# A change to a kernel

A Trainium2 kernel in Tile. Each change is traced through the code before it is run; then its result is given, and at the end why.

## The inputs

From the reference program:

~~~python
D_MODEL = 1024
BATCH = 1
SEQ = 256
DEPTH = 1
D_MIX = D_MODEL
D_MLSTM = D_MIX // 2
D_DIFF = D_MIX - D_MLSTM
ML_HEADS = 4
ML_HD = D_MLSTM // ML_HEADS
CONV_W = 4
CHUNK = 128
DA_HEADS = 4
DA_VD = D_DIFF // DA_HEADS
DA_QD = DA_VD // 2
Q_BLOCK = 128
REL_BUCKETS = 32
REL_MAX_DIST = 128
N_GROUPS = 4
EXP_PER_GROUP = 8
N_EXPERTS = N_GROUPS * EXP_PER_GROUP
TOP_K_FINE = 2
D_FF_EXP = 512
EPS = 1e-6
SUBLN_EPS = 1e-5
IN_COLS = 3 * D_MLSTM + 3 * D_DIFF
kernel_name = 'hybrid_mlstm_diffattn_hmoe'
_drawn_inputs = setup_inputs
def setup_inputs(seed: int = 0) -> dict:
    key = jax.random.key(seed)
    ks = jax.random.split(key, 32)
    f32 = jnp.float32
    def nrm(k, shape, sc):
        return jax.random.normal(k, shape, f32) * sc
    L = DEPTH
    b_i = nrm(ks[7], (L, ML_HEADS), 0.1)
    b_f = jnp.linspace(3.0, 6.0, ML_HEADS, dtype=f32)[None, :] + nrm(ks[8], (L, ML_HEADS), 0.01)
    return {
        'x': nrm(ks[0], (BATCH, SEQ, D_MODEL), 1.0),
        'w_in': nrm(ks[1], (L, D_MODEL, IN_COLS), D_MODEL ** -0.5),
        'conv_w': nrm(ks[2], (L, CONV_W, D_MLSTM), CONV_W ** -0.5),
        'conv_b': nrm(ks[3], (L, D_MLSTM), 0.01),
        'w_mq': nrm(ks[4], (L, ML_HEADS, ML_HD, ML_HD), ML_HD ** -0.5),
        'w_mk': nrm(ks[5], (L, ML_HEADS, ML_HD, ML_HD), ML_HD ** -0.5),
        'w_mgate': nrm(ks[6], (L, 3 * D_MLSTM, 2 * ML_HEADS), 0.1 * (3 * D_MLSTM) ** -0.5),
        'b_mgate': jnp.concatenate([b_i, b_f], axis=-1),
        'm_norm_g': 1.0 + nrm(ks[9], (L, D_MLSTM), 0.02),
        'm_skip': 1.0 + nrm(ks[10], (L, D_MLSTM), 0.02),
        'lambda_qk': nrm(ks[11], (L, 4, DA_QD), 0.1),
        'da_norm_g': 1.0 + nrm(ks[12], (L, DA_VD), 0.02),
        'rel_bias': nrm(ks[13], (REL_BUCKETS, DA_HEADS), 0.2),
        'w_out': nrm(ks[14], (L, D_MIX, D_MODEL), D_MIX ** -0.5),
        'norm1_g': 1.0 + nrm(ks[15], (L, D_MODEL), 0.02),
        'norm2_g': 1.0 + nrm(ks[16], (L, D_MODEL), 0.02),
        'w_rg': nrm(ks[17], (L, D_MODEL, N_GROUPS), D_MODEL ** -0.5),
        'b_rg': nrm(ks[18], (L, N_GROUPS), 0.01),
        'w_re': nrm(ks[19], (L, D_MODEL, N_GROUPS, EXP_PER_GROUP), D_MODEL ** -0.5),
        'b_re': nrm(ks[20], (L, N_GROUPS, EXP_PER_GROUP), 0.01),
        'w_eg': nrm(ks[21], (L, N_EXPERTS, D_MODEL, D_FF_EXP), D_MODEL ** -0.5),
        'w_eu': nrm(ks[22], (L, N_EXPERTS, D_MODEL, D_FF_EXP), D_MODEL ** -0.5),
        'w_ed': nrm(ks[23], (L, N_EXPERTS, D_FF_EXP, D_MODEL), D_FF_EXP ** -0.5),
        'normf_g': 1.0 + nrm(ks[24], (D_MODEL,), 0.02),
    }
def setup_inputs(seed=0):
    import zlib
    import numpy as np
    out = dict(_drawn_inputs(seed))
    spreads = {}
    factors = {'conv_b': 3.477,
     'm_norm_g': 13.716,
     'm_skip': 27.27,
     'da_norm_g': 11.427,
     'b_rg': 15.374,
     'b_re': 20.548,
     'normf_g': 8.111,
     'norm2_g': 5.242}
    for name, (base, spread) in spreads.items():
        noise = np.random.default_rng([zlib.crc32(name.encode()), seed]).standard_normal(out[name].shape)
        drawn = base * np.exp(spread * noise) if base else spread * noise
        out[name] = __import__('jax').numpy.asarray(drawn.astype(out[name].dtype))
    for name, factor in factors.items():
        out[name] = (out[name] * factor).astype(out[name].dtype)
    return out
~~~

## The kernel

This version passes the check below. Parts that the changes do not touch are left out, as marked.

~~~python
import math
from contextlib import ExitStack
import numpy as np
import concourse.bass as bass
import concourse.tile as tile
from concourse import mybir
from concourse._compat import with_exitstack
F32 = mybir.dt.float32
BF16 = mybir.dt.bfloat16
F32R = mybir.dt.float32r
I32 = mybir.dt.int32
U32 = mybir.dt.uint32
AF = mybir.ActivationFunctionType
OP = mybir.AluOpType
AX = mybir.AxisListType
P = 128
S = 256
NT = 2
D = 1024
KD = 8
H = 4
NE = 32
NR = 36
NG = 4
EPG = 8
FF = 512
CAP = 64
NEG = -1.0e30
BIG = 1.0e4
EPS = 1e-6
SUB_EPS = 1e-5
LAM_INIT = 0.2
SET_EXP_LN = "natural_log_exp_and_others"
NWA, NWB, NWZ = 6, 11, 4
NPJ = 4
NST = 4
NWARM, NW1, NW2, NW3 = 11, 4, 14, 4
NL = 3
A_ID, A_COL, A_N = 0, 128, 128 + 45
R_CW, R_CB, R_MN, R_MS, R_DA, R_N1, R_N2 = 0, 16, 20, 24, 28, 29, 37
B_TRI, B_ONE, B_IO, B_IG, B_WR, B_RB, B_N2, B_NF, B_N = 0, 128, 256, 320, 352, 640, 676, 684, 812
M_WQ, M_WK, M_WG, M_SEL, M_BG, M_BKT, M_REL, M_LAM, M_MASK, M_N = 0, 512, 1024, 1408, 1444, 1445, 1829, 1833, 2089, 2345
def packed(i):
# ... lines 44 to 53 left out
    b[:, B_ONE:B_ONE + P] = 1.0
    b[:, B_IO:B_IO + CAP] = np.arange(CAP)
    b[:, B_IG:B_IG + NE] = np.arange(NE) // EPG
    wr = b[:, B_WR:B_WR + KD * NR].reshape(P, KD, NR)
    wr[:, :, :NG] = i["w_rg"].reshape(KD, P, NG).transpose(1, 0, 2)
    wr[:, :, NG:] = i["w_re"].reshape(KD, P, NE).transpose(1, 0, 2)
    b[:, B_RB:B_RB + NG] = i["b_rg"].reshape(1, NG)
    b[:, B_RB + NG:B_RB + NR] = i["b_re"].reshape(1, NE)
    b[:, B_N2:B_N2 + KD] = i["norm2_g"].reshape(P, KD)
    b[:KD, B_NF:B_NF + P] = i["normf_g"].reshape(KD, P)
    m = np.zeros((P, M_N), np.float32)
    m[:, M_MASK:M_MASK + P] = np.where(p[:, None] <= p[None, :], 0.0, NEG)
# ... lines 66 to 68 left out
    for j in range(8):
        m[j::32, M_SEL + (j if j < 4 else 28 + j)] = 1.0
    m[0:4, M_BG], m[32:36, M_BG] = i["b_mgate"].reshape(8)[0:4], i["b_mgate"].reshape(8)[4:8]
    n = 255 - np.arange(384)
# ... lines 73 to 76 left out
    for j in range(384):
        m[bkt[j] if n[j] >= 0 else 32, M_BKT + j] = 8.0 if n[j] >= 0 else NEG
    m[:32, M_REL:M_REL + H] = i["rel_bias"]
    m[32, M_REL:M_REL + H] = 1.0
    m[:, M_LAM:M_LAM + 256] = i["lambda_qk"].reshape(1, 256)
    return {"pack_a": a, "pack_b": b, "pack_m": m}
@with_exitstack
def kernel_body(ctx: ExitStack, tc: tile.TileContext,
                       x, w_in, w_out, w_eg, w_eu, w_ed, pack_a, pack_b, pack_m, out, dbg=None):
    nc = tc.nc
    V, A, G, T, SY = nc.vector, nc.scalar, nc.gpsimd, nc.tensor, nc.sync
    PS = bass.MemoryType.PSUM
    def dap(t, off, ap):
        return bass.AP(tensor=t.tensor, offset=t.offset + off, ap=ap)
    cp = ctx.enter_context(tc.tile_pool(name="cp", bufs=1, side="left"))
    wa = ctx.enter_context(tc.tile_pool(name="wa", bufs=NWA, side="left"))
    dr = ctx.enter_context(tc.tile_pool(name="dr", bufs=1, space=bass.MemoryType.DRAM))
    bx = ExitStack()
    p1, p2, p3, p4 = (bx.enter_context(tc.tile_pool(name=f"p{i}", bufs=1, side="left")) for i in range(1, 5))
    bj, bz = ExitStack(), ExitStack()
    psj = bj.enter_context(tc.tile_pool(name="psj", bufs=1, space=PS, side="left"))
    pz = bz.enter_context(tc.tile_pool(name="pz", bufs=1, side="right"))
    py = bz.enter_context(tc.tile_pool(name="py", bufs=1, side="right"))
    ps = bz.enter_context(tc.tile_pool(name="ps", bufs=1, space=PS, side="right"))
    A.preload_act_table_set(SET_EXP_LN)
    warm = cp.tile([P, P], BF16, name="warm")
    V.memset(warm, 0.0)
    ca = cp.tile([P, A_N], F32, name="ca")
    cb = cp.tile([P, B_N], F32, name="cb")
    cm = p1.tile([P, M_MASK], F32, name="cm")
    mask = p2.tile([P, S], F32, name="mask")
    xs = p4.tile([P, NT, D], F32, name="xs")
# ... lines 109 to 114 left out
    def col(i):
        return ca[:, A_COL + i:A_COL + i + 1]
    def pj():
        return psj.tile([P, 512], F32, name="pj", tag="pj", bufs=NPJ)
    def pm():
        return ps.tile([P, 512], F32, name="pm", tag="pm", bufs=8 - NPJ)
    def t4(shape, dt=F32, name="t4"):
        return p1.tile(shape, dt, name=name, tag="t4", bufs=2)
    behind = [None]
    def rstd_of(ss, n, scale, eps):
        v = cp.tile([P, n], F32, name="rs_v", tag="rs_v", bufs=4)
        r = cp.tile([P, n], F32, name="rs_r", tag="rs_r", bufs=4)
        y = cp.tile([P, n], F32, name="rs_y", tag="rs_y", bufs=4)
        o = cp.tile([P, n], F32, name="rs_o", tag="rs_o", bufs=6)
        V.tensor_scalar(v, ss, scale, eps, op0=OP.mult, op1=OP.add)
        A.activation(r, v, AF.Ln)
        behind[0] = A.activation(r, r, AF.Exp, scale=-0.5)
        V.scalar_tensor_tensor(y, r, -1.0, r, op0=OP.mult, op1=OP.mult)
        V.tensor_scalar(r, r, 0.5, None, op0=OP.mult)
        V.tensor_tensor(y, y, v, op=OP.mult)
        V.scalar_tensor_tensor(o, y, 3.0, r, op0=OP.add, op1=OP.mult)
        return o
    def row_of(c, pool, name):
        p_ = pm()
        for t in range(NT):
            T.matmul(p_[:, t * P:(t + 1) * P], c[:, t:t + 1].to_broadcast([P, P]), ident, start=True, stop=True)
        r = pool.tile([P, S], F32, name=name)
        V.tensor_copy(r, p_[:, :S])
        return r
    def w_half():
        return wa.tile([P, 4, 512], F32, name="w", tag="w")
    def keep_warm(n, pw, after=None):
        wide = warm[:, None, :].to_broadcast([P, 4, P])
        for _ in range(n):
            if after is None:
                T.matmul(pw, warm, wide, start=True, stop=True)
            else:
                with tc.issue_after(after.ins):
                    after = T.matmul(pw, warm, wide, start=True, stop=True)
    keep_warm(NWARM, pm())
    NIN = 3 * D
    blocks = {}
    def load_block(c0, pieces=1):
        hs = []
        for hf in range(2):
            w = w_half()
            n = 4 // pieces
            for i in range(pieces):
                SY.dma_start(w[:, i * n:(i + 1) * n],
                             dap(w_in, (4 * hf + i * n) * P * NIN + c0, [[NIN, P], [P * NIN, n], [1, 512]]))
            hs.append(w)
        blocks[c0] = hs
    load_block(0, 2)
    SY.dma_start(cm, pack_m[:, :M_MASK])
# ... lines 169 to 171 left out
    hH = p3.tile([P, KD, S], F32R, name="hH")
    hL = p3.tile([P, KD, S], F32R, name="hL")
    ss1 = p4.tile([P, NT], F32, name="ss1")
    def split(raw):
        wh = pz.tile([P, 512], F32R, name="wh", tag="wh", bufs=NST)
        wl = pz.tile([P, 512], F32R, name="wl", tag="wl", bufs=NST)
        with tc.high_priority():
            A.activation(wh, raw, AF.Copy)
            V.tensor_tensor(wl, raw, wh.bitcast(F32), op=OP.subtract)
        return wh, wl
    def x_T(k2):
        pt = pm()
        for t in range(NT):
            for j in range(2):
                k = 2 * k2 + j
                T.transpose(pt[:, j * S + t * P:j * S + (t + 1) * P], xs[:, t, k * P:(k + 1) * P], ident)
        for j in range(2):
            k = 2 * k2 + j
            A.activation(hH[:, k], pt[:, j * S:(j + 1) * S], AF.Copy, scale=col(R_N1 + k))
            V.scalar_tensor_tensor(hL[:, k], pt[:, j * S:(j + 1) * S], col(R_N1 + k), hH[:, k].bitcast(F32),
                                   op0=OP.mult, op1=OP.subtract)
    def proj_T(c0):
        o = [pj() for _ in range(2)]
        for k2 in range(4):
            if c0 == 0:
                x_T(k2)
            for k in (2 * k2, 2 * k2 + 1):
                wh, wl = split(blocks[c0][k // 4][:, k % 4])
                for m in range(4):
                    om = o[m // 2][:, (m % 2) * S:(m % 2 + 1) * S]
                    cs = slice(m * P, (m + 1) * P)
                    T.matmul(om, wh[:, cs], hH[:, k], start=(k == 0 and m % 2 == 0), stop=False,
                             skip_group_check=True)
                    T.matmul(om, wh[:, cs], hL[:, k], start=False, stop=False, skip_group_check=True)
                    T.matmul(om, wl[:, cs], hH[:, k], start=False, stop=(k == KD - 1), skip_group_check=True)
        return [o[m // 2][:, (m % 2) * S:(m % 2 + 1) * S] for m in range(4)]
    def proj_tok(c0):
        o = [pj() for _ in range(NT)]
        for k in range(KD):
            wh, wl = split(blocks[c0][k // 4][:, k % 4])
            for t in range(NT):
                ts = slice(t * P, (t + 1) * P)
                T.matmul(o[t], hH[:, k, ts], wh, start=(k == 0), stop=False)
                T.matmul(o[t], hL[:, k, ts], wh, start=False, stop=False)
                T.matmul(o[t], hH[:, k, ts], wl, start=False, stop=(k == KD - 1))
        return o
    cpad = t4([P, H, S + 3], name="cpad")
    V.memset(cpad[:, :, 0:3], 0.0)
    cT = py.tile([P, H, S], F32, name="cT", tag="cT")
    o = proj_T(0)
    load_block(1536)
    for t in range(NT):
        A.activation(t4([P, D], name="sq"), xs[:, t], AF.Square, accum_out=ss1[:, t:t + 1])
    r1 = rstd_of(ss1, NT, 1.0 / D, EPS)
    R1 = row_of(r1, py, "R1")
    with tc.high_priority():
        pt = pm()
        T.matmul(pt[:H, :384], cm[:33, M_REL:M_REL + H], cm[:33, M_BKT:M_BKT + 384], start=True, stop=True)
        brow = p1.tile([H, 384], F32, name="brow")
        V.tensor_copy(brow, pt[:H, :384])
        bdr = dr.tile([H, P, 384], F32, name="bdr")
        SY.dma_start(bdr, brow[:, None, :].to_broadcast([H, P, 384]))
        bt = p2.tile([P, H, S], F32, name="bt")
# ... lines 235 to 242 left out
    for h2 in range(2):
        hs = slice(2 * h2, 2 * h2 + 2)
        A.activation(sg[:, hs], cT[:, hs], AF.Exp, scale=-1.0)
        A.activation(sg[:, hs], sg[:, hs], AF.Ln, bias=1.0)
# ... lines 247 to 249 left out
    ld = p4.tile([P, 2], F32, name="ld")
    lp = p1.tile([P, 2, 64], F32, name="lp")
# ... lines 252 to 254 left out
    nlam = p4.tile([P, 1], F32, name="nlam")
    V.tensor_tensor(nlam, ld[:, 1:2], ld[:, 0:1], op=OP.subtract)
    V.tensor_scalar(nlam, nlam, -LAM_INIT, None, op0=OP.add)
    va = p2.tile([P, NT, H, P + 1], F32, name="va")
# ... lines 259 to 263 left out
    qk = p2.tile([P, H, 2, S], F32, name="qk")
    qT, kT = qk[:, :, 0], qk[:, :, 1]
    for h in range(H):
        pq = pm()
        T.matmul(pq[:, :S], cm[:, M_WQ + h * P:M_WQ + (h + 1) * P], cT[:, h], start=True, stop=True)
        T.matmul(pq[:, S:], cm[:, M_WK + h * P:M_WK + (h + 1) * P], cT[:, h], start=True, stop=True)
        (V.tensor_copy if h % 2 else A.copy)(qk[:, h], pq.rearrange("p (i s) -> p i s", i=2))
    vT = t4([P, H, S], name="vT")
    for h2 in range(2):
# ... lines 273 to 283 left out
    gp = p1.tile([P, S], F32, name="gp")
# ... lines 285 to 287 left out
    def gt(name):
        return p1.tile([4, S], F32, name=name)
    gi, gf, ga, bb, mm = (gt(n) for n in ("gi", "gf", "ga", "bb", "mm"))
    lf, ones_r = ga, one[:4, 0:1].to_broadcast([4, S])
    nm = p2.tile([4, S], F32, name="nm")
# ... lines 293 to 295 left out
    A.activation(ga, ga, AF.Exp, scale=-1.0)
    A.activation(ga, ga, AF.Ln, bias=1.0)
    V.scalar_tensor_tensor(lf, gf, 0.0, ga, op0=OP.min, op1=OP.subtract)
    aa = p1.tile([4, 2, S], F32, name="aa")
# ... lines 300 to 308 left out
    ac = p4.tile([P, 2, NT, H], F32, name="ac")
    V.tensor_copy(ac, pt[:, :16].rearrange("p (i t h) -> p i t h", i=2, t=NT))
    enm = p4.tile([P, NT, H], F32, name="enm")
    A.activation(enm, ac[:, 1], AF.Exp, scale=-1.0)
    qdT = p2.tile([P, H, S], F32, name="qdT")
    kdT = p2.tile([P, H, S], F32, name="kdT")
    o = proj_T(1536)
    load_block(2560)
    for h in range(H):
        V.tensor_tensor(qdT[:, h], o[h], R1, op=OP.mult)
    o = proj_T(2048)
    load_block(1024)
    for h in range(H):
        V.tensor_tensor(kdT[:, h], o[h], R1, op=OP.mult)
    vd = p3.tile([P, NT, 512], F32, name="vd")
    o = proj_tok(2560)
    wo = []
    for j in range(2):
        for kk in (1, 0):
            w = w_half()
            SY.dma_start(w, dap(w_out, kk * 4 * P * D + j * 512, [[D, P], [P * D, 4], [1, 512]]))
            wo.append(w)
    for t in range(NT):
        A.activation(vd[:, t], o[t], AF.Copy, scale=r1[:, t:t + 1])
    hn = py.tile([P, NT, H, P + 1], F32, name="hn", tag="hn")
    st6 = p4.tile([P, H, NT, 6], F32, name="st6")
    mv = p4.tile([P, H, NT, 2], F32, name="mv")
    r_h = p4.tile([P, H, NT], F32, name="r_h")
    v_h = p4.tile([P, H, NT], F32, name="v_h")
    Es = []
    for h in range(H):
        pM = pm()
        T.matmul(pM[:, :S], ident[:4, h:h + 1].to_broadcast([4, P]), nm, start=True, stop=True)
        E = p2.tile([P, S + P], F32, name="E", tag="E", bufs=H)
        V.scalar_tensor_tensor(E[:, :S], pM[:, :S], ac[:, 0, 0, h:h + 1], mask, op0=OP.add, op1=OP.add)
        V.scalar_tensor_tensor(E[:, S:], pM[:, P:S], ac[:, 0, 1, h:h + 1], mask[:, :P], op0=OP.add, op1=OP.add)
        A.activation(E, E, AF.Exp)
        Es.append(E)
    yH = pz.tile([P, KD, S], F32R, name="yH")
    yL = pz.tile([P, KD, S], F32R, name="yL")
    tq = (slice(0, P), slice(P, P + S))
    mx = p4.tile([P, H, 2, NT], F32, name="mx")
    sm_ = p4.tile([P, H, 2, NT], F32, name="sm_")
    sr = p4.tile([P, H, 2, NT], F32, name="sr")
    ls = []
    for h in range(H):
        l = p4.tile([P, 2, S + P], F32, name="l", tag="l", bufs=H)
        ls.append(l)
        pq = [pm(), pm()]
        for t in range(NT):
            for c in range(2):
                cs = slice(c * 64, (c + 1) * 64)
                T.matmul(pq[c][:, tq[t]], qdT[cs, h, t * P:(t + 1) * P], kdT[cs, h, :(t + 1) * P],
                         start=True, stop=True)
        for t in range(NT):
# ... lines 364 to 372 left out
        V.reciprocal(sr[:, h], sm_[:, h])
        V.scalar_tensor_tensor(sr[:, h, 1], sm_[:, h, 0], nlam, sr[:, h, 1], op0=OP.mult, op1=OP.mult)
        for t in range(NT):
            V.scalar_tensor_tensor(l[:, 0, tq[t]], l[:, 1, tq[t]], sr[:, h, 1, t:t + 1], l[:, 0, tq[t]],
                                   op0=OP.mult, op1=OP.add)
    sd = p4.tile([P, H, NT], F32, name="sd")
    pos = []
    for h in range(H):
        pT = pm()
        for i in range(3):
            T.transpose(pT[:, i * P:(i + 1) * P], ls[h][:, 0, i * P:(i + 1) * P], ident)
        aT = ls[h][:, 1]
        A.activation(aT, pT[:, :S + P], AF.Copy)
        if h % 2 == 0:
            po2_ = pm()
        po = po2_[:, (h % 2) * S:(h % 2 + 1) * S]
        pos.append(po)
        vs = slice(h * P, (h + 1) * P)
        T.matmul(po[:, :P], aT[:, :P], vd[:, 0, vs], start=True, stop=True)
        T.matmul(po[:, P:S], aT[:, P:S], vd[:, 0, vs], start=True, stop=False)
        T.matmul(po[:, P:S], aT[:, S:], vd[:, 1, vs], start=False, stop=True)
        for t in range(NT):
            A.activation(p4.tile([P, P], F32, name="sq2", tag="sq2", bufs=2), po[:, t * P:(t + 1) * P], AF.Square,
                         accum_out=sd[:, h, t:t + 1])
    yd = [None] * H
    for h2 in range(2):
        hs = slice(2 * h2, 2 * h2 + 2)
        V.tensor_tensor(sd[:, hs], sd[:, hs], sr[:, hs, 0], op=OP.mult)
        V.tensor_tensor(sd[:, hs], sd[:, hs], sr[:, hs, 0], op=OP.mult)
# ... lines 402 to 404 left out
        for h in (2 * h2, 2 * h2 + 1):
            yd[h] = ls[h][:, 0, :S]
            for t in range(NT):
                V.tensor_scalar(yd[h][:, t * P:(t + 1) * P], pos[h][:, t * P:(t + 1) * P],
                                r_d[:, 2 * (h % 2) + t:2 * (h % 2) + t + 1], 1.0 - LAM_INIT, op0=OP.mult, op1=OP.mult)
    for h2 in range(2):
        pt = pm()
        for h in (2 * h2, 2 * h2 + 1):
            q = (h % 2) * S
            for t in range(NT):
                T.transpose(pt[:, q + t * P:q + (t + 1) * P], yd[h][:, t * P:(t + 1) * P], ident)
        hs = slice(H + 2 * h2, H + 2 * h2 + 2)
        pt = pt.rearrange("p (h s) -> p h s", h=2)
        A.activation(yH[:, hs], pt, AF.Copy, scale=col(R_DA))
# ... lines 419 to 424 left out
    for h in range(H):
        W = Es[h]
        pv = pj()[:, :NT * (P + 1)].rearrange("p (t d) -> p t d", t=NT)
        T.matmul(pv[:, 0], W[:, :P], va[:, 0, h], start=True, stop=True)
        T.matmul(pv[:, 1], W[:, P:S], va[:, 0, h], start=True, stop=False)
        T.matmul(pv[:, 1], W[:, S:], va[:, 1, h], start=False, stop=True)
        (V.tensor_copy if h % 2 else A.copy)(hn[:, :, h], pv)
        for t in range(NT):
            V.bn_stats(st6[:, h, t], hn[:, t, h, :P])
# ... lines 434 to 440 left out
    s_h = rstd_of(v_h.rearrange("p h t -> p (h t)"), H * NT, 1.0, EPS).rearrange("p (h t) -> p h t", h=H)
    V.tensor_tensor(s_h, s_h, r_h, op=OP.mult)
    for h in range(H):
        for t in range(NT):
            V.tensor_scalar(hn[:, t, h, :P], hn[:, t, h, :P], mv[:, h, t, 0:1], s_h[:, h, t:t + 1],
                            op0=OP.subtract, op1=OP.mult)
    o = proj_T(1024)
    zs = py.tile([P, H, S], F32, name="zs", tag="zs")
    for h in range(H):
        V.tensor_tensor(zs[:, h], o[h], R1, op=OP.mult)
    for h2 in range(2):
        hs = slice(2 * h2, 2 * h2 + 2)
        A.activation(zs[:, hs], zs[:, hs], AF.Exp, scale=-1.0)
        A.activation(zs[:, hs], zs[:, hs], AF.Ln, bias=1.0)
        A.activation(zs[:, hs], zs[:, hs], AF.Exp, scale=-1.0)
    for h in range(H):
# ... lines 457 to 459 left out
        tm = py.tile([P, S], F32, name="tm", tag="tm", bufs=2)
# ... lines 461 to 466 left out
    pacc = ctx.enter_context(tc.tile_pool(name="pacc", bufs=1, space=PS, side="left", reuse_waits="tile"))
    acc = [[pacc.tile([P, 512], F32, name=f"acc{j}{t}") for t in range(NT)] for j in range(2)]
    for j in range(2):
        for t in range(NT):
            T.matmul(acc[j][t], ident, xs[:, t, j * 512:(j + 1) * 512], start=True, stop=False, skip_group_check=True)
    bx.close()
    wbs = [ctx.enter_context(tc.tile_pool(name=f"wb{i}", bufs=1, side="left", reuse_waits="tile"))
           for i in range(NWB)]
    xc = ctx.enter_context(tc.tile_pool(name="xc", bufs=1, side="left", reuse_waits="tile"))
    ss2 = cp.tile([P, NT, 2], F32, name="ss2")
    trib = cp.tile([P, P], BF16, name="trib")
    oneb = cp.tile([P, P], BF16, name="oneb")
    V.tensor_copy(trib, tri)
    V.memset(oneb, 1.0)
    x1 = [py.tile([P, NT, 512], F32, name="x1", tag=n) for n in ("cT", "zs")]
    x1c = xc.tile([P, NT, KD, P], F32, name="x1c")
    wr = cb[:, B_WR:B_WR + KD * NR].rearrange("p (k n) -> p k n", k=KD)
    wrg = py.tile([P, KD, NR], F32, name="wrg")
    V.tensor_tensor(wrg, wr, ca[:, A_COL + R_N2:A_COL + R_N2 + KD, None].to_broadcast([P, KD, NR]), op=OP.mult)
    pl, pw = pm(), pm()
    def keep_x1(j, after):
        with tc.issue_after(after.ins):
            for t in range(NT):
                A.copy(x1c[:, t, :, j * 64:(j + 1) * 64],
                       x1[j][:, t].rearrange("p (q k) -> p k q", k=KD))
    for j in range(2):
        js = slice(j * 512, (j + 1) * 512)
        po = acc[j]
        n = 0
        for kk in (1, 0):
            for k in range(4 * kk, 4 * kk + 4):
                wh, wl = split(wo[2 * j + 1 - kk][:, k % 4])
                for t in range(NT):
                    ts = slice(t * P, (t + 1) * P)
                    T.matmul(po[t], yH[:, k, ts], wh, start=False, stop=False, skip_group_check=True)
                    T.matmul(po[t], yL[:, k, ts], wh, start=False, stop=False, skip_group_check=True)
                    T.matmul(po[t], yH[:, k, ts], wl, start=False, stop=(n == KD - 1), skip_group_check=True)
                n += 1
        for t in range(NT):
            V.tensor_copy(x1[j][:, t], po[t])
        x1T = py.tile([P, 4, S], F32, name="x1T", tag="hn")
        for h2 in range(2):
# ... lines 509 to 521 left out
        for t in range(NT):
            A.activation(py.tile([P, 512], BF16, name="tm", tag="tm", bufs=2), po[t], AF.Square,
# ... lines 524 to 526 left out
        if j == 0:
            lg0 = cp.tile([P, NT, NR], F32, name="lg0")
# ... lines 529 to 534 left out
    def sm(name, n, dt=F32):
        return cp.tile([P, NT, n], dt, name=name)
# ... lines 537 to 560 left out
    oh2 = cp.tile([P, NT, 2, NE], F32, name="oh2")
# ... lines 562 to 566 left out
    T.matmul(pr_[:, :NE], trib, oh[:, 0], start=True, stop=True)
    T.matmul(pr_[:, NE:2 * NE], oneb, oh[:, 0], start=True, stop=False)
    pe = T.matmul(pr_[:, NE:2 * NE], trib, oh[:, 1], start=False, stop=True)
    keep_warm(NW3, pw, pe)
    rk = sm("rk", NE)
# ... lines 572 to 585 left out
    mp = ctx.enter_context(tc.tile_pool(name="mp", bufs=1, side="right", reuse_waits="tile"))
    psm = ctx.enter_context(tc.tile_pool(name="psm", bufs=4, space=PS, side="right", reuse_waits="tile"))
    def pmm():
        return psm.tile([P, 512], F32, name="pmm", tag="pmm", bufs=4)
    pgu = po2 = pmm
    wzs = [ctx.enter_context(tc.tile_pool(name=f"wz{i}", bufs=1, side="right", reuse_waits="tile"))
           for i in range(NWZ)]
    order = [wa] + wbs[:7] + [wa] + wbs[7:9] + [wa] + wbs[9:] + [wa] * 3 + wzs
    count = [0]
    def load_w(src, ee, hf, pieces):
        w = []
        for _ in ee:
            w.append(order[count[0] % len(order)].tile([P, 4, 512], F32, name="w", tag="w"))
            count[0] += 1
        w = [v.rearrange("p a b -> p (a b)") for v in w]
        n = 2048 // pieces
        for i in range(pieces):
            for v, e in zip(w, ee):
                SY.dma_start(v[:, i * n:(i + 1) * n], dap(src, e * D * FF + hf * 2048 + i * n, [[4096, P], [1, n]]))
        return w
    def slots(n, G_, Gw):
        pt = pmm()
        for t in range(NT):
            T.transpose(pt[:n, t * P:(t + 1) * P], G_[:, t], ident)
        for i, g in enumerate((G_, Gw)):
            for t in range(NT):
                T.matmul(pt[:n, S + i:S + i + 1], g[:, t], r2[:, t:t + 1], start=(t == 0), stop=(t == NT - 1))
        S_ = mp.tile([P, S], F32R, name="S_", tag="S_", bufs=2)
        rg = mp.tile([P, 2], F32, name="rg", tag="rg", bufs=2)
        V.tensor_copy(S_[:n], pt[:n, :S])
        V.tensor_copy(rg[:n], pt[:n, S:S + 2])
        return S_, rg[:, 1:2], rg[:, 0:1]
    def gather(n, G_):
        xg = mp.tile([P, KD, P], F32, name="xg", tag="xg", bufs=2)
        for k4 in range(2):
            px_ = pmm()
            for i in range(4):
                k = 4 * k4 + i
                for t in range(NT):
                    T.matmul(px_[:, i * P:i * P + n], x1c[:, t, k], G_[:, t], start=(t == 0), stop=(t == NT - 1))
            sc = cb[:, B_N2 + 4 * k4:B_N2 + 4 * k4 + 4, None]
            V.tensor_tensor(xg[:, 4 * k4:4 * k4 + 4, :n], px_.rearrange("p (k s) -> p k s", k=4)[:, :, :n],
                            sc.to_broadcast([P, 4, n]), op=OP.mult)
        return xg
    def hidden(n, sg_, pu_, gs):
        hid = mp.tile([P, 4, P], F32, name="hid", tag="hid", bufs=1)
        V.scalar_tensor_tensor(hid[:n], sg_[:n].rearrange("p (q k) -> p k q", k=4), gs[:n, :1],
                               pu_[:n].rearrange("p (q k) -> p k q", k=4), op0=OP.mult, op1=OP.mult)
        pt = pmm()
        for k in range(4):
            T.transpose(pt[:, k * P:k * P + n], hid[:n, k], ident[:n, :n])
        hT = mp.tile([P, 4, P], F32, name="hT", tag="hT", bufs=1)
        A.copy(hT[:, :, :n], pt.rearrange("p (k s) -> p k s", k=4)[:, :, :n])
        return hT
    def halves(n, oj):
        oH = mp.tile([P, 512], F32R, name="oH", tag="oH", bufs=1)
        oL = mp.tile([P, 512], F32R, name="oL", tag="oL", bufs=1)
        A.copy(oH[:n], oj[:n])
        V.tensor_tensor(oL[:n], oj[:n], oH[:n].bitcast(F32), op=OP.subtract)
        return oH, oL
    def scatter(n, S_, oj, j, stop=False):
        for o_ in halves(n, oj):
            for t in range(NT):
                T.matmul(acc[j][t], S_[:n, t * P:(t + 1) * P], o_[:n], start=False, stop=stop, skip_group_check=True)
    def one_hot(pr):
        es = slice(2 * pr, 2 * pr + 2)
        Gm = mp.tile([P, NT, 2, CAP], F32, name="Gm", tag="Gm", bufs=2)
        V.tensor_tensor(Gm, iota[:, None, None, :].to_broadcast([P, NT, 2, CAP]),
                        rk[:, :, es, None].to_broadcast([P, NT, 2, CAP]), op=OP.is_equal)
        return Gm
    def prep(pr):
        es = slice(2 * pr, 2 * pr + 2)
        Gm = one_hot(pr)
        Gw = mp.tile([P, NT, 2, CAP], F32, name="Gw", tag="Gw", bufs=1)
        Gv, Gwv = (g.rearrange("p t e c -> p t (e c)") for g in (Gm, Gw))
        xg = gather(P, Gv)
        V.tensor_tensor(Gw, Gm, wt[:, :, es, None].to_broadcast([P, NT, 2, CAP]), op=OP.mult)
        return xg, *slots(P, Gv, Gwv)
    def load(pr, pieces=1):
        ws = {}
        for n_, src in (("g", w_eg), ("u", w_eu), ("d", w_ed)):
            for hf in range(2):
                ws[n_, 0, hf], ws[n_, 1, hf] = load_w(src, (2 * pr, 2 * pr + 1), hf, pieces)
        return ws
    def up(ws, n_, xg):
        p_ = pgu()
        for k in range(KD):
            for i in range(2):
                k4 = k % 4
                T.matmul(p_[i * CAP:(i + 1) * CAP], xg[:, k, i * CAP:(i + 1) * CAP],
                         ws[n_, i, k // 4][:, k4 * FF:(k4 + 1) * FF], start=(k == 0), stop=(k == KD - 1))
        return p_
    def gate(ws, xg, rs):
        sg_ = mp.tile([P, FF], F32, name="sg_", tag="sg_", bufs=1)
        A.activation(sg_, up(ws, "g", xg), AF.Silu, scale=rs[:, :1])
        return sg_
    def down(ws, hT, ojs):
        for k in range(4):
            for i in range(2):
                for j in range(2):
                    c0 = (k % 2) * D + j * 512
                    T.matmul(ojs[j][i * CAP:(i + 1) * CAP], hT[:, k, i * CAP:(i + 1) * CAP],
                             ws["d", i, k // 2][:, c0:c0 + 512], start=(k == 0), stop=(k == 3))
        return ojs
    ext = mp.tile([P, NE], F32, name="ext")
    beg = mp.tile([P, NE], F32, name="beg")
    nov = mp.tile([P, 1], I32, name="nov")
    ctr = mp.tile([P, 1], F32, name="ctr")
    def for_the_end():
        pc = pmm()
        T.matmul(pc[:, :NE], oneb, oh[:, 0], start=True, stop=False)
        T.matmul(pc[:, :NE], oneb, oh[:, 1], start=False, stop=True)
        tmp = mp.tile([P, NE], F32, name="tmp")
        V.tensor_scalar(ext, pc[:, :NE], float(CAP), None, op0=OP.is_gt)
        for j in range(2, S // CAP):
            V.scalar_tensor_tensor(ext, pc[:, :NE], float(j * CAP), ext, op0=OP.is_gt, op1=OP.add)
        V.tensor_scalar(tmp, ext, 0.0, 1.0, op0=OP.mult, op1=OP.add)
        V.tensor_tensor_scan(beg, tmp, ext, initial=0.0, op0=OP.mult, op1=OP.add)
        V.tensor_copy(nov, beg[:, NE - 1:NE])
        V.tensor_tensor(beg, beg, ext, op=OP.subtract)
        V.memset(ctr, 0.0)
    LAST = NE // 2 - 1
    ws, pre = load(0), prep(0)
    for pr in range(LAST):
        xg, S_, gs, rs = pre
        if pr:
            pre = prep(pr + 1)
        sg_ = gate(ws, xg, rs)
        hT = hidden(P, sg_, up(ws, "u", xg), gs)
        if not pr:
            pre = prep(1)
        ws_n = load(pr + 1, 2 if pr + 1 == LAST else 1)
        for j, oj in enumerate(down(ws, hT, [po2(), po2()])):
            scatter(P, S_, oj, j)
        if pr == 1:
            for_the_end()
        ws = ws_n
    xg_l, S_l, gs_l, rs_l = pre
    sg_l = gate(ws, xg_l, rs_l)
    tc.keep_in_program_order(A.preload_act_table_set(SET_EXP_LN))
    n_ov = nc.values_load(nov[0:1, 0:1], min_val=0, max_val=2 * S // (CAP + 1))
    with tc.If(n_ov > 0):
        with tc.For_i(0, n_ov, 1):
            dl = mp.tile([P, NE], F32, name="dl")
            se = mp.tile([P, NE], F32, name="se")
# ... lines 731 to 734 left out
            jj = mp.tile([P, 2], F32, name="jj")
            ei = mp.tile([P, 1], I32, name="ei")
# ... lines 737 to 740 left out
            V.tensor_copy(ei, jj[:, 1:2])
            V.tensor_scalar(jj[:, 0:1], jj[:, 0:1], float(CAP), None, op0=OP.mult)
            cr = mp.tile([P, NT, 1], F32, name="cr")
            cw = mp.tile([P, NT, 1], F32, name="cw")
            bx_ = mp.tile([P, NT, NE], F32, name="bx_")
            seb = se[:, None, :].to_broadcast([P, NT, NE])
            V.tensor_tensor(bx_, rk, seb, op=OP.mult)
            V.tensor_reduce(cr, bx_, axis=AX.X, op=OP.add)
            V.tensor_scalar(cr, cr, jj[:, 0:1], None, op0=OP.subtract)
            V.tensor_tensor(bx_, wt, seb, op=OP.mult)
            V.tensor_reduce(cw, bx_, axis=AX.X, op=OP.add)
            eid = SY.value_load(ei[0:1, 0:1], min_val=0, max_val=NE - 1)
            wx = {}
            free_w = [order[(count[0] + n) % len(order)] for n in range(6)]
            for n_, src in (("g", w_eg), ("u", w_eu), ("d", w_ed)):
                v = src.rearrange("o e d f -> (o e) (d f)")[bass.ds(eid, 1)].rearrange("e (p n) -> (e p) n", p=P)
                for hf in range(2):
                    w = free_w.pop(0).tile([P, 4, 512], F32, name="w", tag="w")
                    wx[n_, hf] = w.rearrange("p a b -> p (a b)")
                    SY.dma_start(wx[n_, hf], v[:, hf * 2048:(hf + 1) * 2048])
            Gm = mp.tile([P, NT, 2, CAP], F32, name="Gm", tag="Gm", bufs=2)[:, :, 0]
            Gw = mp.tile([P, NT, 2, CAP], F32, name="Gw", tag="Gw", bufs=1)[:, :, 0]
            V.tensor_tensor(Gm, iota[:, None, :].to_broadcast([P, NT, CAP]), cr.to_broadcast([P, NT, CAP]), op=OP.is_equal)
            V.tensor_tensor(Gw, Gm, cw.to_broadcast([P, NT, CAP]), op=OP.mult)
            xg = gather(CAP, Gm)
            S_, gs, rs = slots(CAP, Gm, Gw)
            pg_, pu_ = pgu(), pgu()
            for n_, p_ in (("g", pg_), ("u", pu_)):
                for k in range(KD):
                    k4 = k % 4
                    T.matmul(p_[:CAP], xg[:, k, :CAP], wx[n_, k // 4][:, k4 * FF:(k4 + 1) * FF],
                             start=(k == 0), stop=(k == KD - 1))
            sg_ = mp.tile([P, 512], F32R, name="oL", tag="oL", bufs=1).bitcast(F32)
            nr = mp.tile([P, 1], F32, name="nr")
            V.tensor_scalar(nr[:CAP], rs[:CAP], -1.0, None, op0=OP.mult)
            A.activation(sg_[:CAP], pg_[:CAP], AF.Exp, scale=nr[:CAP, :1])
            A.activation(sg_[:CAP], sg_[:CAP], AF.Ln, bias=1.0)
            A.activation(sg_[:CAP], sg_[:CAP], AF.Exp, scale=-1.0)
            V.scalar_tensor_tensor(sg_[:CAP], pg_[:CAP], rs[:CAP, :1], sg_[:CAP], op0=OP.mult, op1=OP.mult)
            hT = hidden(CAP, sg_, pu_, gs)
            for j in range(2):
                oj = po2()
                for k in range(4):
                    c0 = (k % 2) * D + j * 512
                    T.matmul(oj[:CAP], hT[:, k, :CAP], wx["d", k // 2][:, c0:c0 + 512], start=(k == 0), stop=(k == 3))
                scatter(CAP, S_, oj, j)
    nfb = order[(count[0] + 6) % len(order)].tile([P, 4, 512], F32, name="w", tag="w").rearrange("p a b -> p (a b)")
    for j in range(2):
        p_ = pmm()
        for k in range(4):
            T.matmul(p_[:, k * P:(k + 1) * P], ident[:KD, 4 * j + k:4 * j + k + 1].to_broadcast([KD, P]),
                     cb[:KD, B_NF:B_NF + P], start=True, stop=True)
        A.copy(nfb[:, j * 512:(j + 1) * 512], p_)
    hT = hidden(P, sg_l, up(ws, "u", xg_l), gs_l)
    ssf = mp.tile([P, 2, NT], F32, name="ssf")
    zt = [mp.tile([P, D], F32, name="xg", tag="xg", bufs=2) for _ in range(NT)]
    for j, oj in enumerate(down(ws, hT, [pgu(), pgu()])):
        js = slice(j * 512, (j + 1) * 512)
        scatter(P, S_l, oj, j, True)
        for t in range(NT):
            A.activation(mp.tile([P, FF], F32, name="sg_", tag="sg_", bufs=1), acc[j][t], AF.Square,
                         accum_out=ssf[:, j, t:t + 1])
            V.tensor_tensor(zt[t][:, js], acc[j][t], nfb[:, js], op=OP.mult)
            if j:
                V.tensor_tensor(ssf[:, 0, t:t + 1], ssf[:, 0, t:t + 1], ssf[:, 1, t:t + 1], op=OP.add)
                rf = rstd_of(ssf[:, 0, t:t + 1], 1, 1.0 / D, EPS)
                V.tensor_scalar(zt[t][:, :512], zt[t][:, :512], rf, None, op0=OP.mult)
                A.activation(zt[t][:, 512:], zt[t][:, 512:], AF.Copy, scale=rf)
                for i, E in enumerate((SY, A)):
                    E.dma_start(dap(out, t * P * D + i * 512, [[D, P], [1, 512]]), zt[t][:, i * 512:(i + 1) * 512])
_BIG = ["x", "w_in", "w_out", "w_eg", "w_eu", "w_ed"]
_OUTS = [((1, 256, 1024), 'float32')]
def laid_out(inputs):
    i = {n: np.ascontiguousarray(a) for n, a in inputs.items()}
    return {**{n: i[n] for n in _BIG}, **packed(i)}
def kernel(**inputs):
    import concourse.bacc as _bacc
    from concourse.bass_utils import run_bass_kernel_spmd as _run
    nc = _bacc.Bacc("TRN2", target_bir_lowering=False, num_devices=1)
    arrays, args = {}, []
    for name, a in laid_out(inputs).items():
        arrays[f"in_{name}_dram"] = a
        args.append(nc.dram_tensor(f"in_{name}_dram", a.shape, mybir.dt.from_np(a.dtype), kind="ExternalInput").ap())
    for i, (shape, dtype) in enumerate(_OUTS):
        args.append(nc.dram_tensor(f"out_{i}_dram", shape, mybir.dt.from_np(np.dtype(dtype)),
                                   kind="ExternalOutput").ap())
    with tile.TileContext(nc, schedule_with_timeline_sim=True) as tc:
        kernel_body(tc, *args)
    r = _run(nc, [arrays], core_ids=[0])
    return r.results[0]["out_0_dram"]
~~~

## The check

Each version is built for the chip and then run in the instruction-level simulator with its race detector on. The run must end, and the outputs must be finite and agree with the reference within bounds. A version can fail by a data race, a semaphore race, a deadlock, NaN or inf, wrong values, a read of memory that it has not written, or a refusal by the build. The simulator fills memory that was never written with NaN and refuses most reads of bytes that still belong to an earlier tile. Tile gives a tile its slot at its first write; tiles of one tag take their slots in the order in which the code first writes them, while other ready work may be reordered; a deadlock over slots is found when the kernel is built. The race detector takes semaphore waits and drains, with what follows from them, as order. Queue order serves between TensorE's matmuls and transposes, except in the row-tile case below; on another engine it does not order a compute instruction's write after an earlier compute instruction's read, whatever the distance. It also counts as data races, when nothing orders them, two engines on one PSUM bank and 32-partition quadrant, reads included; two matmuls from different row tiles of one tiling mode into one bank and quadrant; and two Pool instructions in which different Q7 cores both read or both write the same 16 partitions, the cores being counted from each operand's start partition. A wait on an engine's compute instruction covers its earlier compute instructions. Most reads of SBUF or PSUM bytes last written under another tensor's name are refused, padding included.

## Change 1, to the kernel above

~~~diff
--- before.py
+++ after.py
@@ -1,5 +1,5 @@
 import math
-from contextlib import ExitStack
+from contextlib import ExitStack, nullcontext
 import numpy as np
 import concourse.bass as bass
 import concourse.tile as tile
@@ -31,7 +31,7 @@
 SUB_EPS = 1e-5
 LAM_INIT = 0.2
 SET_EXP_LN = "natural_log_exp_and_others"
-NWA, NWB, NWZ = 6, 11, 4
+NWA, NWB, NWZ = 6, 11, 5
 NPJ = 4
 NST = 4
 NWARM, NW1, NW2, NW3 = 11, 4, 14, 4
@@ -190,20 +190,21 @@
             A.activation(hH[:, k], pt[:, j * S:(j + 1) * S], AF.Copy, scale=col(R_N1 + k))
             V.scalar_tensor_tensor(hL[:, k], pt[:, j * S:(j + 1) * S], col(R_N1 + k), hH[:, k].bitcast(F32),
                                    op0=OP.mult, op1=OP.subtract)
-    def proj_T(c0):
+    def proj_T(c0, behind={}):
         o = [pj() for _ in range(2)]
         for k2 in range(4):
             if c0 == 0:
                 x_T(k2)
             for k in (2 * k2, 2 * k2 + 1):
                 wh, wl = split(blocks[c0][k // 4][:, k % 4])
-                for m in range(4):
-                    om = o[m // 2][:, (m % 2) * S:(m % 2 + 1) * S]
-                    cs = slice(m * P, (m + 1) * P)
-                    T.matmul(om, wh[:, cs], hH[:, k], start=(k == 0 and m % 2 == 0), stop=False,
-                             skip_group_check=True)
-                    T.matmul(om, wh[:, cs], hL[:, k], start=False, stop=False, skip_group_check=True)
-                    T.matmul(om, wl[:, cs], hH[:, k], start=False, stop=(k == KD - 1), skip_group_check=True)
+                with tc.issue_after(behind[k].ins) if k in behind else nullcontext():
+                    for m in range(4):
+                        om = o[m // 2][:, (m % 2) * S:(m % 2 + 1) * S]
+                        cs = slice(m * P, (m + 1) * P)
+                        T.matmul(om, wh[:, cs], hH[:, k], start=(k == 0 and m % 2 == 0), stop=False,
+                                 skip_group_check=True)
+                        T.matmul(om, wh[:, cs], hL[:, k], start=False, stop=False, skip_group_check=True)
+                        T.matmul(om, wl[:, cs], hH[:, k], start=False, stop=(k == KD - 1), skip_group_check=True)
         return [o[m // 2][:, (m % 2) * S:(m % 2 + 1) * S] for m in range(4)]
     def proj_tok(c0):
         o = [pj() for _ in range(NT)]
@@ -376,7 +377,7 @@
             V.scalar_tensor_tensor(l[:, 0, tq[t]], l[:, 1, tq[t]], sr[:, h, 1, t:t + 1], l[:, 0, tq[t]],
                                    op0=OP.mult, op1=OP.add)
     sd = p4.tile([P, H, NT], F32, name="sd")
-    pos = []
+    pos, po_ends = [], []
     for h in range(H):
         pT = pm()
         for i in range(3):
@@ -390,7 +391,7 @@
         vs = slice(h * P, (h + 1) * P)
         T.matmul(po[:, :P], aT[:, :P], vd[:, 0, vs], start=True, stop=True)
         T.matmul(po[:, P:S], aT[:, P:S], vd[:, 0, vs], start=True, stop=False)
-        T.matmul(po[:, P:S], aT[:, S:], vd[:, 1, vs], start=False, stop=True)
+        po_ends.append(T.matmul(po[:, P:S], aT[:, S:], vd[:, 1, vs], start=False, stop=True))
         for t in range(NT):
             A.activation(p4.tile([P, P], F32, name="sq2", tag="sq2", bufs=2), po[:, t * P:(t + 1) * P], AF.Square,
                          accum_out=sd[:, h, t:t + 1])
@@ -444,7 +445,7 @@
         for t in range(NT):
             V.tensor_scalar(hn[:, t, h, :P], hn[:, t, h, :P], mv[:, h, t, 0:1], s_h[:, h, t:t + 1],
                             op0=OP.subtract, op1=OP.mult)
-    o = proj_T(1024)
+    o = proj_T(1024, {2: po_ends[0], 4: po_ends[1], 5: po_ends[2], 6: po_ends[3]})
     zs = py.tile([P, H, S], F32, name="zs", tag="zs")
     for h in range(H):
         V.tensor_tensor(zs[:, h], o[h], R1, op=OP.mult)
@@ -616,7 +617,7 @@
         V.tensor_copy(rg[:n], pt[:n, S:S + 2])
         return S_, rg[:, 1:2], rg[:, 0:1]
     def gather(n, G_):
-        xg = mp.tile([P, KD, P], F32, name="xg", tag="xg", bufs=2)
+        xg = mp.tile([P, KD, P], F32, name="xg", tag="xg", bufs=1)
         for k4 in range(2):
             px_ = pmm()
             for i in range(4):
@@ -628,7 +629,7 @@
                             sc.to_broadcast([P, 4, n]), op=OP.mult)
         return xg
     def hidden(n, sg_, pu_, gs):
-        hid = mp.tile([P, 4, P], F32, name="hid", tag="hid", bufs=1)
+        hid = mp.tile([P, 512], F32R, name="oH", tag="oH", bufs=1).bitcast(F32).rearrange("p (k s) -> p k s", k=4)
         V.scalar_tensor_tensor(hid[:n], sg_[:n].rearrange("p (q k) -> p k q", k=4), gs[:n, :1],
                                pu_[:n].rearrange("p (q k) -> p k q", k=4), op0=OP.mult, op1=OP.mult)
         pt = pmm()
@@ -676,7 +677,7 @@
                          ws[n_, i, k // 4][:, k4 * FF:(k4 + 1) * FF], start=(k == 0), stop=(k == KD - 1))
         return p_
     def gate(ws, xg, rs):
-        sg_ = mp.tile([P, FF], F32, name="sg_", tag="sg_", bufs=1)
+        sg_ = mp.tile([P, FF], F32R, name="oL", tag="oL", bufs=1).bitcast(F32)
         A.activation(sg_, up(ws, "g", xg), AF.Silu, scale=rs[:, :1])
         return sg_
     def down(ws, hT, ojs):
@@ -793,12 +794,13 @@
         A.copy(nfb[:, j * 512:(j + 1) * 512], p_)
     hT = hidden(P, sg_l, up(ws, "u", xg_l), gs_l)
     ssf = mp.tile([P, 2, NT], F32, name="ssf")
-    zt = [mp.tile([P, D], F32, name="xg", tag="xg", bufs=2) for _ in range(NT)]
+    zt = order[(count[0] + 7) % len(order)].tile([P, 4, 512], F32, name="w", tag="w").rearrange("p a b -> p (a b)")
+    zt = [zt[:, t * D:(t + 1) * D] for t in range(NT)]
     for j, oj in enumerate(down(ws, hT, [pgu(), pgu()])):
         js = slice(j * 512, (j + 1) * 512)
         scatter(P, S_l, oj, j, True)
         for t in range(NT):
-            A.activation(mp.tile([P, FF], F32, name="sg_", tag="sg_", bufs=1), acc[j][t], AF.Square,
+            A.activation(mp.tile([P, KD, P], F32, name="xg", tag="xg", bufs=1).rearrange("p k s -> p (k s)")[:, :FF], acc[j][t], AF.Square,
                          accum_out=ssf[:, j, t:t + 1])
             V.tensor_tensor(zt[t][:, js], acc[j][t], nfb[:, js], op=OP.mult)
             if j:
~~~

### Trace

1. The diff, hunk by hunk.
- Import of `nullcontext`: no buffer.
- `NWZ` 4 to 5: one more `wz` pool of one `[P, 4, 512]` fp32 tile (8 KiB per partition); `order` grows from 21 to 22 entries.
- `proj_T` gains `behind`: `tc.issue_after` edges on TensorE around the 12 matmuls of chosen `k`.
- `po_ends` collects the last `po` matmul of each head.
- `proj_T(1024, ...)` places `k` = 2, 4, 5, 6 behind `po_ends[0..3]`.
- `gather`: tag `xg` goes from `bufs=2` to `bufs=1`.
- `hidden`: `hid` moves onto tag `oH` (`bufs=1`), an F32R tile bitcast to F32.
- `gate`: `sg_` moves onto tag `oL` (`bufs=1`), the same way.
- `zt` becomes one `w` tile from `order[(count[0] + 7) % len(order)]`.
- The final Square's dummy output moves from tag `sg_` to tag `xg`.

2. The `issue_after` edges. Each runs from a `po` matmul, written earlier in the code, to a later matmul on the same engine. Can they close a cycle? `po` lives in `pm` slots and depends on `aT` and `vd`, none of which depends on `proj_T(1024)`. The `pj` and `wh`/`wl` slots of that projection are written after `pv` in program order. All four edges point forward. The parameter `behind` shadows the outer list only inside `proj_T`, which does not call `rstd_of`.

3. SBUF space. Added: 8 KiB for `wz4`. Removed from `mp`: one `xg` slot (8·128·4 = 4096 B), `hid` (2048 B), tag `sg_` (2048 B; both users are moved). That is 8192 B against 8192 B, a net growth of zero.

4. Tag `xg` with one slot in the main loop. Trip `pr = 0`: `prep(0)` writes xg0, `gate` and `up(ws, "u", xg)` read it, then `prep(1)` writes xg1. Trip `pr = 1`: `pre = prep(pr + 1)` writes xg2 before `gate(ws, xg, rs)` reads xg1. So the VectorE write of xg2 needs the release of xg1, which needs both `up` groups of that trip. Do those depend on xg2? They read xg1, `ws` and write `pmm` tiles. The `pmm` order is px_a, px_b (gather 2), pt (slots 2), p_g, p_u, with `bufs=4`. p_g is the fourth and needs only a slot freed by the previous trip. p_u is the fifth. If px_a, px_b, pt and p_g hold the four slots, px_a and px_b are released only by the `V.tensor_tensor(xg[...], px_...)` that waits for xg1. pt is released by `V.tensor_copy(S_[:n], ...)` and `V.tensor_copy(rg[:n], ...)`, and p_g by the Silu. `S_` and `rg` have two slots: S_2 needs S_0 released, which `scatter` of trip 0 does. Other ready work may be reordered, so pt or p_g can free a slot for p_u. This cycle need not close in trips 1 to 14, though it is tight.

5. Tags `oH` and `oL` in the main loop. The `oL` order per trip is `sg_`, oL(j=0), oL(j=1). `sg_` is read by `hidden` before `halves` writes. The next `sg_` waits for the `scatter` matmuls of j=1, which precede it in the code. The `oH` order is `hid`, oH(0), oH(1); `hid` is read by four transposes before `A.copy(oH[:n], oj[:n])`. Each wait points backwards, and every byte read (`hid[:n]`, all 512 columns of `sg_`) is written under the new tile first. The operands are SBUF, four-byte, written by ScalarE or VectorE.

6. The last pair, across the `If`. Trip `pr = 14` runs `prep(15)`, giving `xg_l`. After the loop, `sg_l = gate(ws, xg_l, rs_l)` takes the only `oL` slot. Their last readers come after the conditional block: `hT = hidden(P, sg_l, up(ws, "u", xg_l), gs_l)`. Both tiles are therefore live through `with tc.If(n_ov > 0)`.

7. What the block allocates. Inside, `xg = gather(CAP, Gm)` creates a tile of tag `xg`. In the passing code there are two slots: `xg_l` holds one and the overflow gather takes the other. Now `bufs=1`, and the slot is held by `xg_l`. The tiles of this tag are first written in code order: `xg_l`, then the inner `xg`. The inner write `V.tensor_tensor(xg[:, 4 * k4:4 * k4 + 4, :n], ...)` needs the release of `xg_l`, which needs the `up(ws, "u", xg_l)` matmuls. Those stand after the block, and an `If` block is scheduled as one unit with nothing from outside interleaved.

8. Could those matmuls be moved ahead of the block? Their output is a `pmm` tile created after the inner `pmm` tiles (`px_`, `pt`, `pg_`, `pu_`, `oj`) and after the two `p_` tiles for `nfb`. Tiles of one tag are first written in code order, so `up`'s tile cannot be written before the inner `px_`. The inner VectorE write needs `xg_l` released, the release needs the outer matmuls, and these need the block to have run. The cycle is closed on every schedule.

9. The same for `oL`. Inside, `sg_ = mp.tile([P, 512], F32R, name="oL", tag="oL", bufs=1).bitcast(F32)` was placed on `oL` while `sg_l` held tag `sg_`. Now `sg_l` holds the single `oL` slot. Its reader is the `V.scalar_tensor_tensor(hid[:n], sg_[:n]...)` after the block, which writes an `oH` tile ordered after the inner `hid` and `oH` tiles and reads the outer `pu_`. `A.activation(sg_[:CAP], pg_[:CAP], AF.Exp, ...)` thus has no slot: a second cycle. The value of `n_ov` is a run-time matter; the block is traced and given slots at build whatever it is.

10. The `w` indices. `count[0]` ends at 16·12 = 192, and 192 mod 22 = 16. The last pair holds entries 180..191, indices 4..15. `free_w` takes 16..21, `nfb` index 198 mod 22 = 0, `zt` index 199 mod 22 = 1. `order` is wa(0), wbs0..6 (1..7), wa(8), wbs7..8 (9, 10), wa(11), wbs9..10 (12, 13), wa (14..16), wz (17..21). Index 1 is `wbs[0]`, last used by count 177, pair 14, released after its `gate`. Live `wa` tiles: 8, 11, 14, 15, 16, 0, six of `NWA` = 6. It fits. `zt[t][:, js]` is written for both j before the DMAs read it.

11. The final Square onto tag `xg`. It needs `xg_l` released, which happens at the last `up`, earlier in the code. The view `[:, :FF]` is 512 fp32 columns, written only. No fault here.

12. Weighing. Steps 2, 3, 5, 10 and 11 close. Step 4 is a possible slot cycle that reordering may avoid. Steps 7 to 9 give a certain one: `xg_l` and `sg_l` each hold the only slot of their tag across the `If`, and the block asks for both tags. A deadlock over slots is found at build, before any simulated race or value. The forecast is a deadlock reported when the kernel is built.

Verdict before the run: it deadlocks (chance of passing: 5 in 100).

### Result

The version deadlocked.

~~~text
DeadlockException: Deadlock detected!
Tile xg_4032 (needed by I-3972, BassTileConditionalBlock from kernel.py::728) is waiting for a slot of tag 'xg' (without tag= or offset=, a tile's tag is its name) of pool 'mp' (bufs=1); all of that tag's slots are held by xg_3790.
If the tiles on a line above must be live at the same time, raise bufs= for their tag or give some of them another tag.
  line 829, in kernel: with tile.TileContext(nc, schedule_with_timeline_sim=True) as tc:
~~~

## Trying a fix

Steps 7 and 8 found this: likely the inner gather's tile is `xg_4032`, `xg_l` is `xg_3790`, and I-3972 is the conditional block. Step 9's `oL` cycle, unreported, also catches the block's `halves`. Both need storage free at the block; raising `bufs` would spend the saved bytes.

~~~diff
--- before.py
+++ after.py
@@ -617,6 +617,6 @@
         V.tensor_copy(rg[:n], pt[:n, S:S + 2])
         return S_, rg[:, 1:2], rg[:, 0:1]
-    def gather(n, G_):
-        xg = mp.tile([P, KD, P], F32, name="xg", tag="xg", bufs=1)
+    def gather(n, G_, pool=mp, tag="xg"):
+        xg = pool.tile([P, KD, P], F32, name=tag, tag=tag, bufs=1)
         for k4 in range(2):
             px_ = pmm()
@@ -677,6 +677,6 @@
                          ws[n_, i, k // 4][:, k4 * FF:(k4 + 1) * FF], start=(k == 0), stop=(k == KD - 1))
         return p_
-    def gate(ws, xg, rs):
-        sg_ = mp.tile([P, FF], F32R, name="oL", tag="oL", bufs=1).bitcast(F32)
+    def gate(ws, xg, rs, pool=mp, tag="oL"):
+        sg_ = pool.tile([P, FF], F32R, name=tag, tag=tag, bufs=1).bitcast(F32)
         A.activation(sg_, up(ws, "g", xg), AF.Silu, scale=rs[:, :1])
         return sg_
@@ -723,5 +723,5 @@
         ws = ws_n
     xg_l, S_l, gs_l, rs_l = pre
-    sg_l = gate(ws, xg_l, rs_l)
+    sg_l = gate(ws, xg_l, rs_l, order[(count[0] + 9) % len(order)], "w")
     tc.keep_in_program_order(A.preload_act_table_set(SET_EXP_LN))
     n_ov = nc.values_load(nov[0:1, 0:1], min_val=0, max_val=2 * S // (CAP + 1))
@@ -764,5 +764,5 @@
             V.tensor_tensor(Gm, iota[:, None, :].to_broadcast([P, NT, CAP]), cr.to_broadcast([P, NT, CAP]), op=OP.is_equal)
             V.tensor_tensor(Gw, Gm, cw.to_broadcast([P, NT, CAP]), op=OP.mult)
-            xg = gather(CAP, Gm)
+            xg = gather(CAP, Gm, order[(count[0] + 8) % len(order)], "w")
             S_, gs, rs = slots(CAP, Gm, Gw)
             pg_, pu_ = pgu(), pgu()
~~~

Counts 200 and 201 modulo 22 give entries 2 and 3, `wbs[1]` and `wbs[2]`. Their last tiles, counts 178 and 179, are pair 14's down weights, whose readers precede the block. `free_w`, `nfb` and `zt` use entries 16 to 21, 0 and 1. The smaller tiles fit the 8 KiB slots, adding no space. The remaining risk is a fault hidden behind the deadlock; step 4's tight order evidently built. Passing is likely. Chance of passing: 85 in 100.

The patched version passed the check.

The run confirms that the patched version builds and passes the check, with `bufs=1` for `xg` kept. It does not test the `oL` hunk alone, so that second cycle is not proven by a run, and the patched version was not run on a chip. The patch cures the fault and keeps every hunk's aim. `sg_l` now waits for the readers of the tile before it in `wbs[2]`, matmuls of pair 14's `down`; on `oL` it would have waited for pair 14's last `scatter`.

## Why change 1 failed

The deciding rule is in the message: the conditional block itself is what waits for the slot. A tile that is written before a `tc.If` and read after it, by instructions that cannot be moved ahead of the block, therefore cannot share a one-slot tag of one pool with a tile of the block. In the passing kernel these lines were protected by `bufs=2` for `xg` and by the separate tag `sg_` for `sg_l`.

On a chip. The build stops while the instructions are being ordered, so no program exists and nothing reaches a chip.

The trace in hindsight. The forecast before the first run was right, and steps 6 to 8 decided it on printed lines. One step is false: step 10 says that `wbs[0]`, last used by count 177, is "released after its `gate`". Count 177 is offset 9 of pair 14 (168..179), a "d" weight, read by `down`. The doubt of step 4 is settled: the patched version keeps `bufs=1` in the main loop and builds. Step 2's claim about what `aT` depends on passes through left-out lines 364 to 372.

To carry over. When a tag loses slots or a tile moves onto another tag, list the tiles written before a `tc.If` block and read after it, and check that they leave enough slots of that pool and tag for the tiles that the block allocates from it. The same tag name in another pool is other storage, as with `w` in the patch.
